# A change to a kernel

A Trainium2 kernel in raw Bass. Each change is traced through the code before it is run; then its result is given, and at the end why.

## The inputs

From the reference program:

~~~python
D_MODEL = 1024
BATCH = 1
SEQ = 256
DEPTH = 1
DEC_BATCH = 8
DEC_SEQ = 8
PAST_LEN = 2048
PAGE_SIZE = 128
D_CONV = D_MODEL // 2
CONV_WIDTH = 31
DN_HEADS = 4
DN_HEAD_DIM = 128
DN_WIDTH = DN_HEADS * DN_HEAD_DIM
SHORT_WIDTH = 4
DELTA_CHUNK = 64
N_EXPERTS = 32
TOP_K = 4
D_FF = D_MODEL
SWIGLU_LIMIT = 7.0
SWIGLU_ALPHA = 1.702
MOE_BLOCK = 128
EPS = 1e-6
D_IN = 2 * D_CONV + 4 * DN_WIDTH + 2 * DN_HEADS + 2 * D_MODEL
kernel_name = "hybrid_conformer_conv_gated_deltanet_moe_step"
_drawn_inputs = setup_inputs
def setup_inputs(seed: int = 0) -> dict:
    key = jax.random.key(seed)
    ks = jax.random.split(key, 32)
    f32 = jnp.float32
    def nrm(k, shape, scale):
        return jax.random.normal(k, shape, f32) * scale
    dt = jnp.exp(jax.random.uniform(ks[12], (DEPTH, DN_HEADS), f32)
                 * (np.log(0.1) - np.log(0.001)) + np.log(0.001))
    dt_bias = dt + jnp.log(-jnp.expm1(-dt))
    return {
        'x_prompt': nrm(ks[0], (BATCH, SEQ, D_MODEL), 1.0),
        'x_sample': nrm(ks[1], (DEC_BATCH, DEC_SEQ, D_MODEL), 1.0),
        'state_conv': nrm(ks[2], (DEPTH, DEC_BATCH, CONV_WIDTH - 1, D_CONV), 0.5),
        'state_short_conv': nrm(ks[3], (DEPTH, DEC_BATCH, SHORT_WIDTH - 1, 3 * DN_WIDTH), 1.0),
        'state_delta': nrm(ks[4], (DEPTH, DEC_BATCH, DN_HEADS, DN_HEAD_DIM, DN_HEAD_DIM), 0.05),
        'norm1_g': 1.0 + nrm(ks[5], (DEPTH, D_MODEL), 0.02),
        'w_in': nrm(ks[6], (DEPTH, D_MODEL, D_IN), D_MODEL ** -0.5),
        'conv_dw_w': nrm(ks[7], (DEPTH, CONV_WIDTH, D_CONV), CONV_WIDTH ** -0.5),
        'conv_dw_b': nrm(ks[8], (DEPTH, D_CONV), 0.02),
        'conv_ln_g': 1.0 + nrm(ks[9], (DEPTH, D_CONV), 0.02),
        'conv_ln_b': nrm(ks[10], (DEPTH, D_CONV), 0.02),
        'w_conv_out': nrm(ks[11], (DEPTH, D_CONV, D_MODEL), D_CONV ** -0.5),
        'short_conv_w': nrm(ks[13], (DEPTH, SHORT_WIDTH, 3 * DN_WIDTH), SHORT_WIDTH ** -0.5),
        'a_log': jnp.log(jax.random.uniform(ks[14], (DEPTH, DN_HEADS), f32, 1.0, 16.0)),
        'dt_bias': dt_bias,
        'delta_norm_g': 1.0 + nrm(ks[15], (DEPTH, DN_HEAD_DIM), 0.02),
        'w_delta_out': nrm(ks[16], (DEPTH, DN_WIDTH, D_MODEL), DN_WIDTH ** -0.5),
        'w_merge_out': nrm(ks[17], (DEPTH, D_MODEL, D_MODEL), D_MODEL ** -0.5),
        'norm2_g': 1.0 + nrm(ks[18], (DEPTH, D_MODEL), 0.02),
        'router_w': nrm(ks[19], (DEPTH, D_MODEL, N_EXPERTS), D_MODEL ** -0.5),
        'router_b': nrm(ks[20], (DEPTH, N_EXPERTS), 0.01),
        'w_gate_up': nrm(ks[21], (DEPTH, N_EXPERTS, D_MODEL, 2 * D_FF), D_MODEL ** -0.5),
        'b_gate_up': nrm(ks[22], (DEPTH, N_EXPERTS, 2 * D_FF), 0.01),
        'w_down': nrm(ks[23], (DEPTH, N_EXPERTS, D_FF, D_MODEL), D_FF ** -0.5),
        'b_down': nrm(ks[24], (DEPTH, N_EXPERTS, D_MODEL), 0.01),
        'final_norm_g': 1.0 + nrm(ks[25], (D_MODEL,), 0.02),
    }
def setup_inputs(seed=0):
    import zlib
    import numpy as np
    out = dict(_drawn_inputs(seed))
    spreads = {}
    factors = {'b_gate_up': 8.0, 'b_down': 8.0, 'final_norm_g': 2.796}
    for name, (base, spread) in spreads.items():
        noise = np.random.default_rng([zlib.crc32(name.encode()), seed]).standard_normal(out[name].shape)
        drawn = base * np.exp(spread * noise) if base else spread * noise
        out[name] = __import__('jax').numpy.asarray(drawn.astype(out[name].dtype))
    for name, factor in factors.items():
        out[name] = (out[name] * factor).astype(out[name].dtype)
    return out
~~~

## The kernel

This version passes the check below. Parts that the changes do not touch are left out, as marked.

~~~python
from contextlib import ExitStack
import numpy as np
import concourse.bass as bass
from concourse import mybir
ALU = mybir.AluOpType
ACT = mybir.ActivationFunctionType
F32 = mybir.dt.float32
I32 = mybir.dt.int32
U32 = mybir.dt.uint32
P = 128
D = 1024
KD = D // P
NP, NSEQ, TS = 256, 8, 8
NS = NSEQ * TS
N = NP + NS
TILES = [(0, 128), (128, 128), (256, 64)]
NT = len(TILES)
CW, SW = 31, 4
CC = 4
QC = 12
H = 4
E = 32
SLOTS = 64
LATE = 32
LATER = (N - SLOTS) // LATE
EPS = 1e-6
LIMIT, ALPHA = 7.0, 1.702
GATE0, VAL0, Q0, K0, V0, Z0, GA0, GB0, NCH = 0, 4, 8, 12, 16, 20, 24, 32, 40
RING = 4
CPW, CSW = CW - 1 + NP, CW - 1 + TS
SPW, SSW = SW - 1 + NP, SW - 1 + TS
CEXT, SEXT = CPW + NSEQ * CSW, SPW + NSEQ * SSW
LEVELS = 7
SAMPLE_LEVELS = 3
Q_SCALE = P ** -0.5
COMBINE_BANKS = [(6, 7), (4, 5), (6, 7)]
FRONT_STORES = [("cext_out", 16 * (1 + CC)), ("qext_out", 16 * (1 + NSEQ)), ("s_out", 32)]
PARAMS = [("g1", KD), ("g2", KD), ("dw_w", CC * CW), ("dw_b", CC), ("ln_g", CC), ("ln_b", CC),
          ("sc_w", QC * SW), ("dn_g", 1), ("a_log", H), ("dt_bias", H), ("router_b", E)]
CONSTS = [("ident", P), ("ones", P), ("incl", P), ("before", P), ("levels", LEVELS * P),
          ("incl_s", NS), ("same_s", NS), ("seq_s", NSEQ), ("iota", N), ("later", LATER)]
def offsets(fields):
    at, out = 0, {}
    for name, size in fields:
        out[name] = (at, size)
        at += size
    return out, at
PAR, NPAR = offsets(PARAMS)
CON, NCON = offsets(CONSTS)
# ... lines 50 to 52 left out
    def put(name, a):
        o, w = CON[name]
        c[:a.shape[0], o:o + w] = a
# ... lines 56 to 70 left out
    def __init__(self, sem, base=0):
        self.sem, self.base, self.n = sem, base, 0
    def done(self, instruction):
        instruction.then_inc(self.sem, 1)
        self.n += 1
    def wait(self, engine):
        engine.wait_ge(self.sem, self.base + self.n)
def hybrid_step(nc, xT, x_prompt, x_sample, w_main, w_ab, params, consts, conv_state, short_state,
# ... lines 79 to 81 left out
    with ExitStack() as ctx:
        made = {}
        def sem(name):
            if name not in made:
                made[name] = ctx.enter_context(nc.semaphore(name))
            return made[name]
        SIZE = 53200
        arena = ctx.enter_context(nc.sbuf_tensor("arena", [P, SIZE], F32))
        ps = ctx.enter_context(nc.psum_tensor("ps", [P, 8, 512], F32))
        def region(at, *shape):
            n = int(np.prod(shape))
            assert at + n <= SIZE, (at, shape)
            v = arena[:, at:at + n]
            if len(shape) == 1:
                return v
            names = "abcd"[:len(shape)]
            return v.rearrange(f"p ({' '.join(names)}) -> p {' '.join(names)}",
                               **{m: s for m, s in zip(names[1:], shape[1:])})
# ... lines 100 to 103 left out
        def take(*shape):
            r = region(at[0], *shape)
            at[0] += int(np.prod(shape))
            return r
# ... lines 108 to 114 left out
        late_at = at[0]
# ... lines 116 to 134 left out
        def rows(t):
            return slice(0, P) if t < 2 else slice(P - NS, P)
        def h2_of(t):
            return h2[:, t] if t < 2 else xs[rows(2), 2]
        e_at = 0
        wring = region(0, RING, KD, P)
        x_fm = region(4096, KD, N)
# ... lines 142 to 146 left out
        f = [15416]
        def early(*shape):
            r = region(f[0], *shape)
            f[0] += int(np.prod(shape))
            return r
        qext = early(QC, SEXT)
        qkv = early(QC, N)
        s0 = early(NSEQ * H, P)
        sgA, sgB = early(KD, N), early(KD, N)
        zs = early(H, N)
        mixed = early(KD, N)
        con = early(NCON)
        par = early(NPAR)
        wab = early(KD, 8)
        ab = early(NT, 8)
        gd = early(NT, H)
        beta = early(NT, H)
        t1, t2 = early(NT, H), early(NT, H)
        rb, rb_y, rb_t = early(N), early(N), early(N)
        qk_y = region(6656, KD, N)
        qk_t = region(late_at, KD, N)
        on_y = region(8960, H, N)
        on_t = region(0, H, N)
        sm = early(NT, 8)
        ekl = early(NT, H)
        assert f[0] <= base, f[0]
        wco = s0.rearrange("p a b -> p (a b)").rearrange("p (k n) -> p k n", k=CC)
        wdo = region(15416, H, D)
        dT = region(0, H, N)
        kbT = region(1280, H, N)
        kq = region(2560, 2, H, N)
        vbT = region(5120, H, N)
# ... lines 179 to 181 left out
        tI = region(10240, NT, H, P)
        tT = region(11776, NT, H, P)
        u_sb = region(13312, NT, H, P)
        kg, vb, mT, w_sb, vnew = (region(late_at + n * NT * H * P, NT, H, P) for n in range(5))
        w2T = region(late_at + 2 * NT * H * P, H, NS)
        s_p = region(14848, H, P)
        oT = region(1280, H, N)
        osq = region(7680, H, N)
        vm = region(10240, NSEQ, P)
        wm = region(0, KD, D)
        h2T = region(8192, KD, N)
        rw = region(10752, KD, E)
        bdn = region(11008, D)
        gmT = region(12032, N)
        logit = region(12352, NT, E)
        top = region(12448, NT, 8)
        topi = region(12472, NT, 8).bitcast(U32)
        topf = region(12496, NT, 8)
        hot = region(12520, E)
        mask = region(12640, NT, E)
        junk = region(13000, D)
        rsm = region(12552, 64)
        fg = region(0, D)
        yout = region(2048, NT, D)
        def cst(name, rows=P):
            o, w = CON[name]
            return con[0:rows, o:o + w]
        def prm(name):
            o, w = PAR[name]
            return par[:, o:o + w]
        ones, before, cid = cst("ones"), cst("before"), cst("ident")
# ... lines 213 to 218 left out
        def seqs(a):
            return a[:, NP:N].rearrange("p (s t) -> p s t", s=NSEQ)
        def heads(b, rows, n):
            return ps[0:rows, b, :].rearrange("p (h n) -> p h n", h=H)[:, :, 0:n]
        def over(a, rows, *shape):
            return a.to_broadcast([rows, *shape])
        def tok(t):
            return slice(TILES[t][0], TILES[t][0] + TILES[t][1])
        block = ctx.enter_context(nc.Block())
        @block.sync
        def _(sp):
            sp.dma_start(x_fm, xT).then_inc(sem("ld_xT"), 16)
            sp.dma_start(wab, w_ab).then_inc(sem("ld_ab"), 16)
            for j in range(RING):
                sp.dma_start(wring[:, j], w_main[j]).then_inc(sem(f"ld_w{j}"), 16)
            with sp.Fori(1, NCH // RING) as i:
                for j in range(RING):
                    sp.wait_ge(sem("u_mm"), i * RING + (j - RING + 1))
                    sp.dma_start(wring[:, j], w_main[bass.ds(i * RING + j, 1)].rearrange(
                        "o p k n -> (o p) k n")).then_inc(sem(f"ld_w{j}"), 16)
            sp.wait_ge(sem("short_done"), 1)
            sp.wait_ge(sem("qext_out"), 16 * (1 + NSEQ))
            sp.dma_start(wdo, w_delta_out.rearrange("(k p) n -> p k n", p=P)).then_inc(sem("ld_wdo"), 16)
            sp.wait_ge(sem("co_mm"), KD)
            sp.dma_start(s0, state_delta.rearrange("s h k v -> k (s h) v")).then_inc(sem("ld_s0"), 16)
            sp.wait_ge(sem("do_mm"), KD)
            sp.dma_start(wm, w_merge_out.rearrange("(k p) n -> p k n", p=P)).then_inc(sem("ld_wm"), 16)
            sp.dma_start(rw, router_w.rearrange("(k p) n -> p k n", p=P)).then_inc(sem("ld_rw"), 16)
            sp.dma_start(bdn[0:E], b_down).then_inc(sem("ld_rw"), 16)
            def load_gu(e, p):
                for r in range(KD // 2):
                    sp.dma_start(gu[p][:, 2 * r:2 * r + 2], w_gate_up[bass.ds(e, 1), 2 * r * P:2 * (r + 1) * P, :]
                                 .rearrange("o (k p) n -> p (o k) n", p=P)).then_inc(sem(f"ld_gu{p}_{r}"), 16)
            def load_dn(e):
                for r in range(2):
                    sp.dma_start(dn[:, 4 * r:4 * r + 4], w_down[bass.ds(e, 1), 4 * r * P:4 * (r + 1) * P, :]
                                 .rearrange("o (k p) n -> p (o k) n", p=P)).then_inc(sem(f"ld_dn{r}"), 16)
            sp.wait_ge(sem("routed"), 1)
            for name, value in FRONT_STORES:
                sp.wait_ge(sem(name), value)
            sp.dma_start(bg, b_gate_up).then_inc(sem("ld_bg"), 16)
            load_gu(0, 0)
            load_dn(0)
            load_gu(1, 1)
            blocks = sp.alloc_register("sp_blocks")
            sp.reg_mov(blocks, 0)
            def released(e):
                sp.wait_ge(sem("y_mm"), e + 1)
                later = sp.value_load(flags[0:1, bass.ds(e * LATER, 1)], min_val=0, max_val=1)
                with sp.If(later):
                    with sp.Fori(0, LATER) as b:
                        f = sp.value_load(flags[0:1, bass.ds(e * LATER + b, 1)], min_val=0, max_val=1)
                        with sp.If(f):
                            sp.reg_add(blocks, blocks, 1)
                    sp.wait_ge(sem("late_y_mm"), sp.snap(blocks))
                    sp.sem_inc(sem("late_released"), 1)
            with sp.Fori(0, E // 2 - 1) as i:
                for p in range(2):
                    released(2 * i + p)
                    load_dn(2 * i + (p + 1))
                    load_gu(2 * i + (p + 2), p)
            released(E - 2)
            load_dn(E - 1)
            released(E - 1)
            sp.dma_start(fg, final_g.rearrange("(o n) -> o n", o=1).to_broadcast([P, D])).then_inc(sem("ld_bg"), 16)
        @block.gpsimd
        def _(pool):
            pool.memset(cext[:, :, 0:CW - 1], 0.0).then_inc(sem("zeros"), 1)
            pool.memset(qext[:, :, 0:SW - 1], 0.0).then_inc(sem("zeros"), 1)
            for j in range(CC):
                pool.dma_start(cext_s[:, j, :, 0:CW - 1], conv_state[:, j]).then_inc(sem("ld_hist"), 16)
            for s in range(NSEQ):
                pool.dma_start(qext_s[:, :, s, 0:SW - 1], short_state[:, :, s]).then_inc(sem("ld_hist"), 16)
            pool.dma_start(xs[:, 0:2], x_prompt.rearrange("(t p) n -> p t n", p=P)).then_inc(sem("ld_x"), 16)
            pool.dma_start(xs[0:NS, 2], x_sample).then_inc(sem("ld_x"), 16)
            pool.dma_start(wco, w_conv_out.rearrange("(k p) n -> p k n", p=P)).then_inc(sem("ld_wco"), 16)
            pool.wait_ge(sem("glu"), 2 * CC)
            pool.wait_ge(sem("ld_hist"), 16 * (CC + NSEQ))
            pool.dma_start(conv_p, cext[:, :, CPW - (CW - 1):CPW]).then_inc(sem("cext_out"), 16)
            for j in range(CC):
                pool.dma_start(conv_s[:, j], cext_s[:, j, :, TS:]).then_inc(sem("cext_out"), 16)
            pool.wait_ge(sem("u_evac"), Z0)
            pool.dma_start(short_p, qext[:, :, SPW - (SW - 1):SPW]).then_inc(sem("qext_out"), 16)
            for s in range(NSEQ):
                pool.dma_start(short_s[:, :, s], qext_s[:, :, s, TS:]).then_inc(sem("qext_out"), 16)
            pool.wait_ge(sem("s_p_done"), 2)
            pool.dma_start(delta_p.rearrange("h k v -> k h v"), s_p).then_inc(sem("s_out"), 16)
            pool.wait_ge(sem("s_s_done"), H)
            pool.dma_start(delta_s.rearrange("s h k v -> k (s h) v"), s0).then_inc(sem("s_out"), 16)
            pool.wait_ge(sem("y_out"), NT)
            pool.dma_start(y_prompt.rearrange("(t p) n -> p t n", p=P), yout[:, 0:2]).then_inc(sem("y_stored"), 16)
            pool.dma_start(y_sample, yout[0:NS, 2]).then_inc(sem("y_stored"), 16)
            pool.wait_ge(sem("y_stored"), 32)
            for name, value in FRONT_STORES:
                pool.wait_ge(sem(name), value)
        @block.scalar
        def _(act):
            def root(y, v, count):
                act.wait_ge(sem("root_in"), count)
                act.activation(y, v, ACT.Sqrt).then_inc(sem("root_out"), 1)
            act.dma_start(con, consts).then_inc(sem("ld_con"), 16)
# ... lines 320 to 323 left out
            for k in range(KD):
                act.activation(mixed[:, k], x_fm[:, k], ACT.Square).then_inc(sem("x_squared"), 1)
            act.wait_ge(sem("ld_con"), 64)
            act.activation(prm("a_log"), prm("a_log"), ACT.Exp).then_inc(sem("decay_act"), 1)
            root(rb_y, rb, 1)
            act.wait_ge(sem("sp_in"), 1)
            act.activation(t2, t2, ACT.Exp, scale=-1.0).then_inc(sem("decay_act"), 1)
            act.wait_ge(sem("sp_in"), 2)
            act.activation(t2, t2, ACT.Ln).then_inc(sem("decay_act"), 1)
            act.activation(beta, ab[:, :, H:2 * H], ACT.Sigmoid).then_inc(sem("decay_act"), 1)
            act.wait_ge(sem("x_norm_mm"), 1)
            for c in range(NCH):
                act.wait_ge(sem("u_mm"), c + 1)
                src = ps[:, c % 4, 0:N]
                if c < VAL0:
                    act.activation(sg[:, c], src, ACT.Sigmoid).then_inc(sem("u_evac"), 1)
                elif c < Q0:
                    act.activation(csq[:, c - VAL0], src, ACT.Copy).then_inc(sem("u_evac"), 1)
                elif c < Z0:
                    act.activation(qext[:, c - Q0, SW - 1:SPW], src[:, 0:NP], ACT.Copy)
                    act.activation(qext_s[:, c - Q0, :, SW - 1:], seqs(src), ACT.Copy).then_inc(sem("u_evac"), 1)
                elif c < GA0:
                    act.activation(zs[:, c - Z0], src, ACT.Silu).then_inc(sem("u_evac"), 1)
                elif c < GB0:
                    act.activation(sgA[:, c - GA0], src, ACT.Sigmoid).then_inc(sem("u_evac"), 1)
                else:
                    act.activation(sgB[:, c - GB0], src, ACT.Sigmoid).then_inc(sem("u_evac"), 1)
            act.wait_ge(sem("c_centred"), 1)
            act.activation(csq, cacc, ACT.Square).then_inc(sem("c_squared"), 1)
            root(rb_y, rb, 2)
            act.wait_ge(sem("c_normed"), 1)
            for j in range(CC):
                act.activation(cacc[:, j], cacc[:, j], ACT.Silu, scale=prm("ln_g")[:, j:j + 1],
                               bias=prm("ln_b")[:, j:j + 1]).then_inc(sem("c_act"), 1)
            act.wait_ge(sem("short_done"), 1)
            act.activation(qkv, qkv, ACT.Silu).then_inc(sem("qkv_act"), 1)
            act.wait_ge(sem("qkv_act"), 1)
            act.activation(x_fm, qkv[:, 0:2 * H], ACT.Square).then_inc(sem("qkv_act"), 1)
            root(qk_y, x_fm, 3)
            for t in range(NT):
                n = TILES[t][1]
                act.wait_ge(sem("prep_mm"), t + 1)
                if t == 0:
                    act.wait_ge(sem("co_done"), 1)
                act.activation(eg[:, :, tok(t)], heads(0, P, n), ACT.Exp).then_inc(sem("eg_ready"), 1)
                act.wait_ge(sem("d_pre"), t + 1)
                act.activation(dT[0:n, :, tok(t)], dT[0:n, :, tok(t)], ACT.Exp).then_inc(sem("d_exp"), 1)
                act.wait_ge(sem("ekl_pre"), t + 1)
# ... lines 372 to 387 left out
            act.wait_ge(sem("o_mm"), 1)
            act.activation(oT[:, :, 0:P], heads(7, P, P), ACT.Copy).then_inc(sem("o_copied"), 1)
            act.wait_ge(sem("o_mm"), 2)
            act.activation(oT[:, :, P:2 * P], heads(7, P, P), ACT.Copy).then_inc(sem("o_copied"), 1)
            act.wait_ge(sem("x_mm"), 1)
            act.wait_ge(sem("w2_read"), 1)
            xv = ps[:, 2, :].rearrange("p (h s a t) -> p h s a t", h=H, s=NSEQ, a=2)
            for h in range(H):
                i = act.activation(oT[:, h, NP:].rearrange("p (s t) -> p s t", s=NSEQ), xv[:, h, :, 1], ACT.Copy)
                i.then_inc(sem("o_copied"), 1)
            act.wait_ge(sem("o_done"), 1)
            act.activation(osq, oT, ACT.Square).then_inc(sem("o_squared"), 1)
            root(on_y, osq, 4)
            act.wait_ge(sem("x2_done"), 2 * NT)
            for t in range(NT):
                n = TILES[t][1]
                if t:
                    act.wait_ge(sem("x2_ss"), t)
                act.activation(junk[0:n], xs[0:n, t], ACT.Square,
                               accum_out=stat[0:n, t:t + 1]).then_inc(sem("x2_ss"), 1)
            root(stat_y, stat, 5)
            for t in range(NT):
                n = TILES[t][1]
                act.wait_ge(sem("top_ready"), t + 1)
                r = rows(t)
# ... lines 413 to 419 left out
            with act.Fori(0, E // 2) as i:
                for p in range(2):
                    e = 2 * i + p
                    act.wait_ge(sem("clamped"), e + 1)
                    act.activation(actb, tmp, ACT.Sigmoid, scale=ALPHA).then_inc(sem("sig"), 1)
                    act.wait_ge(sem("x_gathered"), e + 2)
                    act.wait_ge(sem("xg_mm"), e + 1)
# ... lines 427 to 436 left out
                    with act.If(later):
                        with act.Fori(0, LATER) as b:
                            f = act.value_load(flags[0:1, bass.ds(e * LATER + b, 1)], min_val=0, max_val=1)
                            with act.If(f):
# ... lines 441 to 445 left out
                                act.activation(actb[0:2 * LATE], tmp[0:2 * LATE], ACT.Sigmoid,
                                               scale=ALPHA).then_inc(sem("late_sig"), 1)
                                act.wait_ge(sem("late_t_mm"), m + 1)
                                act.activation(actT[:, :, 0:2 * LATE], heads(1, P, 2 * LATE), ACT.Copy)
# ... lines 450 to 452 left out
                                act.reg_add(blocks, blocks, 1)
            act.wait_ge(sem("all_added"), 1)
            for t in range(NT):
                n = TILES[t][1]
                act.activation(yout[0:n, t], xs[0:n, t], ACT.Square,
                               accum_out=stat[0:n, t:t + 1]).then_inc(sem("x2_ss"), 1)
            root(stat_y, stat, 6)
        @block.tensor
        def _(pe):
            pe.wait_ge(sem("ld_con"), 64)
            for k in range(KD):
                pe.wait_ge(sem("x_squared"), k + 1)
                i = pe.matmul(ps[:, 4, 0:N], ones, mixed[:, k], start=(k == 0), stop=(k == KD - 1))
            i.then_inc(sem("x_norm_mm"), 1)
            pe.wait_ge(sem("h_ready"), KD)
            pe.wait_ge(sem("ld_ab"), 16)
            for t in range(NT):
                n = TILES[t][1]
                for k in range(KD):
                    i = pe.matmul(ps[0:n, 5, 8 * t:8 * t + 8], hT[:, k, tok(t)], wab[:, k],
                                  start=(k == 0), stop=(k == KD - 1))
            i.then_inc(sem("ab_mm"), 1)
            def project(j):
                for k in range(KD):
                    i = pe.matmul(ps[:, j, 0:N], wring[:, j, k], hT[:, k], start=(k == 0), stop=(k == KD - 1))
                i.then_inc(sem("u_mm"), 1)
# ... lines 479 to 492 left out
            for j in range(CC):
                i = pe.matmul(ps[:, 5, 0:N], ones, csq[:, j], start=(j == 0), stop=(j == CC - 1))
            i.then_inc(sem("c_sum_mm"), 1)
            pe.wait_ge(sem("c_act"), CC)
            pe.wait_ge(sem("ld_wco"), 16)
            for m in range(KD):
                if m >= 4:
                    pe.wait_ge(sem("co_evac"), m - 3)
                for k in range(CC):
                    i = pe.matmul(ps[:, m % 4, 0:N], wco[:, k, m * P:(m + 1) * P], cacc[:, k],
                                  start=(k == 0), stop=(k == CC - 1))
                i.then_inc(sem("co_mm"), 1)
            pe.wait_ge(sem("qkv_act"), 2)
            for c in range(2 * H):
                if c >= 2:
                    pe.wait_ge(sem("qk_ss"), c - 1)
                pe.matmul(ps[:, 4 + c % 2, 0:N], ones, x_fm[:, c], start=True, stop=True).then_inc(sem("qk_mm"), 1)
            pe.wait_ge(sem("qk_norm"), 2)
            pe.wait_ge(sem("g_ready"), 1)
            pe.wait_ge(sem("decay_act"), 4)
            pe.wait_ge(sem("co_evac"), KD)
            for t in range(NT):
                n = TILES[t][1]
                incl = cst("incl") if t < 2 else cst("incl_s", NS)
                same = ones if t < 2 else cst("same_s", NS)
                if t:
                    pe.wait_ge(sem("prep_read"), t)
                    pe.wait_ge(sem("vb_ready"), t)
                for h in range(H):
                    pe.matmul(heads(0, P, n)[:, h], over(gd[0:n, t, h:h + 1], n, P), incl, start=True, stop=True)
                    pe.matmul(heads(1, P, n)[:, h], over(beta[0:n, t, h:h + 1], n, P), cid[0:n, 0:n],
                              start=True, stop=True)
                    pe.transpose(heads(5, n, P)[:, h], kT[:, h, tok(t)], cid)
                pe.matmul(ps[0:n, 2, 0:H], incl, gd[0:n, t], start=True, stop=True)
                pe.matmul(ps[0:n, 2, H:2 * H], same, gd[0:n, t], start=True, stop=True).then_inc(sem("prep_mm"), 1)
                pe.wait_ge(sem("kb_ready"), t + 1)
                for h in range(H):
# ... lines 530 to 612 left out
            for h in range(H):
                i = pe.matmul(heads(5, P, NS)[:, h], vnew[0:NS, 2, h], scT[0:NS, h, tok(2)], start=True, stop=True)
            i.then_inc(sem("o_mm"), 1)
            pe.wait_ge(sem("o_copied"), 2)
            for h in range(H):
                pe.wait_ge(sem("vm_ready"), h + 1)
                if h:
                    pe.wait_ge(sem("s_s_done"), h)
                for c in range(2):
                    i = pe.matmul(ps[:, 6 + c, :], kg[0:NS, 2, h],
                                  vm[0:NS, 4 * c:4 * c + 4].rearrange("p s n -> p (s n)"), start=True, stop=True)
                i.then_inc(sem("vm_mm"), 1)
            pe.wait_ge(sem("o_squared"), 1)
            for h in range(H):
                i = pe.matmul(ps[:, h, 0:N], ones, osq[:, h], start=True, stop=True)
            i.then_inc(sem("on_mm"), 1)
            pe.wait_ge(sem("og_ready"), 1)
            pe.wait_ge(sem("ld_wdo"), 16)
            for m in range(KD):
                if m >= 4:
                    pe.wait_ge(sem("do_evac"), m - 3)
                elif m >= 2:
                    pe.wait_ge(sem("s_s_done"), H)
                for h in range(H):
                    i = pe.matmul(ps[:, 4 + m % 4, 0:N], wdo[:, h, m * P:(m + 1) * P], oT[:, h],
                                  start=(h == 0), stop=(h == H - 1))
                i.then_inc(sem("do_mm"), 1)
            pe.wait_ge(sem("do_evac"), KD)
            pe.wait_ge(sem("ld_wm"), 16)
            for t in range(NT):
                for c in range(2):
                    for k in range(KD):
                        i = pe.matmul(ps[0:TILES[t][1], 2 * t + c, :], mixed[:, k, tok(t)],
                                      wm[:, k, c * 512:(c + 1) * 512], start=(k == 0), stop=(k == KD - 1))
                    i.then_inc(sem("m_mm"), 1)
            pe.wait_ge(sem("h2_ready"), NT)
            for k in range(KD):
                if k >= 2:
                    pe.wait_ge(sem("h2_evac"), k - 1)
                for t in range(NT):
                    n = TILES[t][1]
                    i = pe.transpose(ps[:, 6 + k % 2, tok(t)], h2_of(t)[:, k * P:(k + 1) * P], ident[rows(t), rows(t)])
                i.then_inc(sem("h2_mm"), 1)
# ... lines 656 to 678 left out
            for t in range(NT):
                for c in range(2):
                    pe.matmul(ps[0:TILES[t][1], banks[t][c], :], gmT[0:E, tok(t)],
                              bdn[0:E, c * 512:(c + 1) * 512], start=True, stop=True).then_inc(sem("bd_mm"), 1)
            def gather(slots, ready, done, i):
                pe.wait_ge(ready, i)
                for t in range(NT):
                    for c in range(2):
                        m = pe.matmul(ps[slots * c:slots * (c + 1), 3, :], pk[rows(t), t, 0:slots],
                                      h2_of(t)[:, c * 512:(c + 1) * 512], start=(t == 0), stop=(t == NT - 1))
                m.then_inc(done, 1)
            def turn(out, rows_in):
                n = rows_in.shape[0]
                if n == P:
                    return pe.transpose(out, rows_in, ident)
                return pe.matmul(out, rows_in, ident[0:n, 0:n], start=True, stop=True)
            def turn_x(slots, ready, done, i):
                pe.wait_ge(ready, i)
                for j in range(4):
                    m = turn(ps[:, 3, j * 2 * slots:(j + 1) * 2 * slots], xt[0:2 * slots, j * P:(j + 1) * P])
                m.then_inc(done, 1)
            def up(slots, outs, tokens, s, w, waits, done):
                for q in range(4):
                    pe.matmul(outs[q], s[:, q, 0:slots], bg, start=True, stop=False)
                for k in range(KD):
                    if waits is not None and k % 2 == 0:
                        pe.wait_ge(waits[k // 2][0], waits[k // 2][1])
                    for q in range(4):
                        m = pe.matmul(outs[q], tokens[:, k % 4, k // 4], w[:, k, q * 512:(q + 1) * 512],
                                      start=False, stop=(k == KD - 1))
                m.then_inc(done, 1)
            def down(slots, arrived, ready, done, i):
                pe.wait_ge(ready, i)
                for k in range(KD):
                    if arrived is not None and k % 4 == 0:
                        pe.wait_ge(sem(f"ld_dn{k // 4}"), arrived)
                    for c in range(2):
                        a = (k // 4) * slots
                        m = pe.matmul(ps[slots * c:slots * (c + 1), 2, :], actT[:, k % 4, a:a + slots],
                                      dn[:, k, c * 512:(c + 1) * 512], start=(k == 0), stop=(k == KD - 1))
                m.then_inc(done, 1)
            def combine(t, g, y, done):
                for c in range(2):
                    m = pe.matmul(ps[0:TILES[t][1], COMBINE_BANKS[t][c], :], g(c)[:, tok(t)], y(c), start=True, stop=True)
                m.then_inc(done, 1)
# ... lines 724 to 786 left out
        def _(dve):
            step = Steps(sem("vector_step"))
            def link(instruction):
                step.done(instruction)
                step.wait(dve)
            tt, ts, stt, cp = dve.tensor_tensor, dve.tensor_scalar, dve.scalar_tensor_tensor, dve.tensor_copy
            def root(y, v, temp, count):
                dve.wait_ge(sem("root_out"), count)
                link(dve.reciprocal(y, y))
                link(tt(temp, y, y, ALU.mult))
                link(stt(out=temp, in0=temp, scalar=-0.5, in1=v, op0=ALU.mult, op1=ALU.mult))
                link(stt(out=y, in0=temp, scalar=1.5, in1=y, op0=ALU.add, op1=ALU.mult))
            step.done(dve.memset(ab, 0.0))
            step.wait(dve)
            dve.wait_ge(sem("ld_con"), 64)
            link(cp(g2, prm("g2")))
            dve.wait_ge(sem("x_norm_mm"), 1)
            ts(rb, ps[:, 4, 0:N], 1.0 / D, EPS, ALU.mult, ALU.add).then_inc(sem("root_in"), 1)
            root(rb_y, rb, rb_t, 1)
            for k in range(KD):
                stt(out=hT[:, k], in0=x_fm[:, k], scalar=prm("g1")[:, k:k + 1], in1=rb_y,
                    op0=ALU.mult, op1=ALU.mult).then_inc(sem("h_ready"), 1)
            dve.wait_ge(sem("ab_mm"), 1)
            step.done(cp(ab[:, 0:2], ps[:, 5, 0:16].rearrange("p (t n) -> p t n", t=2)))
            link(cp(ab[0:NS, 2], ps[0:NS, 5, 16:24]))
            link(tt(t1, ab[:, :, 0:H], over(prm("dt_bias").unsqueeze(1), P, NT, H), ALU.add))
            stt(out=t2, in0=t1, scalar=-1.0, in1=t1, op0=ALU.mult, op1=ALU.max).then_inc(sem("sp_in"), 1)
            dve.wait_ge(sem("decay_act"), 2)
            ts(t2, t2, 1.0, None, ALU.add).then_inc(sem("sp_in"), 1)
            dve.wait_ge(sem("decay_act"), 3)
            link(stt(out=t1, in0=t1, scalar=0.0, in1=t2, op0=ALU.max, op1=ALU.add))
# ... lines 818 to 856 left out
            dve.wait_ge(sem("c_sum_mm"), 1)
            link(ts(rb, ps[:, 4, 0:N], 1.0 / (CC * P), None, ALU.mult))
            tt(cacc, cacc, over(rb.unsqueeze(1), P, CC, N), ALU.subtract).then_inc(sem("c_centred"), 1)
            dve.wait_ge(sem("c_sum_mm"), 2)
            dve.wait_ge(sem("c_centred"), 1)
            ts(rb, ps[:, 5, 0:N], 1.0 / (CC * P), EPS, ALU.mult, ALU.add).then_inc(sem("root_in"), 1)
            root(rb_y, rb, rb_t, 2)
            tt(cacc, cacc, over(rb_y.unsqueeze(1), P, CC, N), ALU.mult).then_inc(sem("c_normed"), 1)
            for m in range(KD):
                dve.wait_ge(sem("co_mm"), m + 1)
                tt(mixed[:, m], ps[:, m % 4, 0:N], sgA[:, m], ALU.mult).then_inc(sem("co_evac"), 1)
            dve.wait_ge(sem("qkv_act"), 1)
            for c in range(2 * H):
                dve.wait_ge(sem("qk_mm"), c + 1)
                ts(x_fm[:, c], ps[:, 4 + c % 2, 0:N], EPS, None, ALU.add).then_inc(sem("qk_ss"), 1)
            dve.wait_ge(sem("qk_ss"), 2 * H)
            dve.memset(rb, 0.0).then_inc(sem("root_in"), 1)
            root(qk_y, x_fm, qk_t, 3)
            for a in range(2):
                stt(out=qkv[:, a * H:(a + 1) * H], in0=qkv[:, a * H:(a + 1) * H], scalar=(Q_SCALE, 1.0)[a],
                    in1=qk_y[:, a * H:(a + 1) * H], op0=ALU.mult, op1=ALU.mult).then_inc(sem("qk_norm"), 1)
            dve.wait_ge(sem("qk_norm"), 2)
            dve.wait_ge(sem("cext_out"), 16 * (1 + CC))
            dve.memset(stat, 0.0).then_inc(sem("co_done"), 1)
            for t in range(NT):
                n = TILES[t][1]
                dve.wait_ge(sem("prep_mm"), t + 1)
                tt(kbT[:, :, tok(t)], heads(1, P, n), kT[:, :, tok(t)], ALU.mult).then_inc(sem("kb1"), 1)
                step.done(cp(sm[0:n, t], ps[0:n, 2, 0:8]))
                tt(vbT[:, :, tok(t)], heads(1, P, n), vT[:, :, tok(t)], ALU.mult).then_inc(sem("kb_ready"), 1)
                step.wait(dve)
                dve.wait_ge(sem("eg_ready"), t + 1)
                for h in range(H):
                    i = ts(dT[0:n, h, tok(t)], heads(0, n, n)[:, h], sm[0:n, t, h:h + 1], 0.0,
                           ALU.subtract, ALU.min)
                    if h < H - 1:
# ... lines 893 to 931 left out
            dve.wait_ge(sem("s_mm"), 1)
            cp(s_p, heads(0, P, P)).then_inc(sem("s_p_done"), 1)
            dve.wait_ge(sem("ks_mm"), 1)
            tt(w_sb[:, 1], vb[:, 1], heads(1, P, P), ALU.subtract).then_inc(sem("w_ready"), 1)
# ... lines 936 to 951 left out
            dve.wait_ge(sem("x_mm"), 2)
            cp(w_sb[0:NS, 2], heads(3, NS, P)).then_inc(sem("w_ready"), 1)
            dve.wait_ge(sem("v_mm"), 3)
            cp(vnew[0:NS, 2], heads(4, NS, P)).then_inc(sem("v_ready"), 1)
            dve.wait_ge(sem("v_ready"), 3)
            dve.wait_ge(sem("inv_t2"), SAMPLE_LEVELS - 1)
            dve.wait_ge(sem("inv_t1"), LEVELS - 1)
            s0v = s0.rearrange("p (s h) n -> p h s n", h=H)
            for h in range(H):
                if h:
                    dve.wait_ge(sem("vm_mm"), h)
                tt(vm[0:NS], over(vnew[0:NS, 2, h].unsqueeze(1), NS, NSEQ, P),
                   over(cst("seq_s", NS).unsqueeze(2), NS, NSEQ, P), ALU.mult).then_inc(sem("vm_ready"), 1)
                last = eg[:, h, NP + TS - 1:N:TS]
                link(tt(s0v[:, h], s0v[:, h], over(last.unsqueeze(2), P, NSEQ, P), ALU.mult))
                dve.wait_ge(sem("vm_mm"), h + 1)
                for c in range(2):
                    i = tt(s0v[:, h, 4 * c:4 * c + 4], s0v[:, h, 4 * c:4 * c + 4],
                           ps[:, 6 + c, :].rearrange("p (s n) -> p s n", s=4), ALU.add)
                    if c == 0:
                        step.done(i)
                i.then_inc(sem("s_s_done"), 1)
            dve.wait_ge(sem("o_mm"), 3)
            dve.wait_ge(sem("o_copied"), 2 + H)
            tt(oT[:, :, NP:], oT[:, :, NP:], heads(5, P, NS), ALU.add).then_inc(sem("o_done"), 1)
            dve.wait_ge(sem("on_mm"), 1)
            ts(osq, ps[:, 0:H, 0:N], 1.0 / P, EPS, ALU.mult, ALU.add).then_inc(sem("root_in"), 1)
            root(on_y, osq, on_t, 4)
            dve.wait_ge(sem("o_done"), 1)
            link(tt(oT, oT, on_y, ALU.mult))
            stt(out=oT, in0=oT, scalar=prm("dn_g"), in1=zs, op0=ALU.mult, op1=ALU.mult).then_inc(sem("og_ready"), 1)
            for m in range(KD):
                dve.wait_ge(sem("do_mm"), m + 1)
                link(tt(rb, ps[:, 4 + m % 4, 0:N], sgB[:, m], ALU.mult))
                tt(mixed[:, m], mixed[:, m], rb, ALU.add).then_inc(sem("do_evac"), 1)
                dve.wait_ge(sem("do_evac"), m + 1)
            dve.wait_ge(sem("ld_x"), 32)
            for t in range(NT):
                n = TILES[t][1]
                for c in range(2):
                    dve.wait_ge(sem("m_mm"), 2 * t + c + 1)
                    tt(xs[0:n, t, c * 512:(c + 1) * 512], xs[0:n, t, c * 512:(c + 1) * 512],
                       ps[0:n, 2 * t + c, :], ALU.add).then_inc(sem("x2_done"), 1)
            dve.wait_ge(sem("x2_ss"), NT)
            ts(stat, stat, 1.0 / D, EPS, ALU.mult, ALU.add).then_inc(sem("root_in"), 1)
            root(stat_y, stat, stat_t, 5)
            for t in range(NT):
                n = TILES[t][1]
                ts(h2_of(t), xs[0:n, t], stat_y[0:n, t:t + 1], None, ALU.mult).then_inc(sem("h2_ready"), 1)
            for k in range(KD):
                dve.wait_ge(sem("h2_mm"), k + 1)
                ts(h2T[:, k], ps[:, 6 + k % 2, 0:N], g2[:, k:k + 1], None, ALU.mult).then_inc(sem("h2_evac"), 1)
            dve.wait_ge(sem("ld_con"), 64)
            step.done(dve.memset(pos, -1.0))
# ... lines 1006 to 1056 left out
            def place(e, iot, slots, ready):
                for t in range(NT):
                    i = ts(pk[rows(t), t, 0:slots], iot(rows(t)), pos[rows(t), t, bass.ds(e, 1)], None, ALU.is_equal)
                    i.then_inc(sem("place_step") if t < NT - 1 else ready, 1)
            def weigh(e, out, iot):
                for t in range(NT):
                    i = ts(out(t), iot(rows(t)), pos[rows(t), t, bass.ds(e, 1)],
                           gates[rows(t), t, bass.ds(e, 1)], ALU.is_equal, ALU.mult)
                    i.then_inc(sem("place_step"), 1)
            def select(e, p):
                cp(sel[p], over(ident_on[:, bass.ds(e * 4, 4)].unsqueeze(2), P, 4, SLOTS)).then_inc(sem("sel_ready"), 1)
            def move_x(out, slots, mm, ready, i):
                dve.wait_ge(mm, i)
                src = ps[:, 3, 0:8 * slots].rearrange("p (j c s) -> p j c s", j=4, c=2)
                g = g2.rearrange("p (c j) -> p j c", c=2)
                for c in range(2):
                    i = tt(out[:, :, c], src[:, :, c], over(g[:, :, c].unsqueeze(2), P, 4, slots), ALU.mult)
                    i.then_inc(sem("place_step") if c == 0 else ready, 1)
            def clamp(n, gate, mm, clamped, i):
                dve.wait_ge(mm, i + 1)
                ts(tmp[0:n], gate, LIMIT, None, ALU.min).then_inc(clamped, 1)
            def swiglu(n, upper, sig, ready, chain, i):
                dve.wait_ge(sig, i + 1)
                tt(tmp[0:n], tmp[0:n], actb[0:n], ALU.mult).then_inc(chain, 1)
                dve.wait_ge(chain, 2 * i + 1)
                ts(actb[0:n], upper, -LIMIT, LIMIT, ALU.max, ALU.min).then_inc(chain, 1)
                dve.wait_ge(chain, 2 * i + 2)
                stt(out=actb[0:n], in0=actb[0:n], scalar=1.0, in1=tmp[0:n], op0=ALU.add, op1=ALU.mult).then_inc(ready, 1)
            def add(t, mm, done, i):
                n = TILES[t][1]
                dve.wait_ge(mm, NT * i + (t + 1))
                for c in range(2):
                    part = xs[0:n, t, c * 512:(c + 1) * 512]
                    tt(part, part, ps[0:n, COMBINE_BANKS[t][c], :], ALU.add).then_inc(done, 1)
# ... lines 1091 to 1133 left out
            dve.wait_ge(sem("x2_ss"), 2 * NT)
            ts(stat, stat, 1.0 / D, EPS, ALU.mult, ALU.add).then_inc(sem("root_in"), 1)
            root(stat_y, stat, stat_t, 6)
            for t in range(NT):
# ... lines 1138 to 1140 left out
INS = [("xT", (P, KD, N)), ("x_prompt", (NP, D)), ("x_sample", (NS, D)),
# ... lines 1142 to 1146 left out
OUTS = [("y_prompt", (NP, D)), ("y_sample", (NS, D)), ("conv_p", (P, CC, CW - 1)),
# ... lines 1148 to 1150 left out
    def chunks(a):
        return a.reshape(a.shape[0] // P, P, *a.shape[1:]).swapaxes(0, 1)
# ... lines 1153 to 1176 left out
def kernel(**inputs):
# ... lines 1178 to 1182 left out
    for name, shape in INS:
# ... lines 1184 to 1186 left out
        args.append(nc.dram_tensor(f"in_{name}", shape, F32, kind="ExternalInput").ap())
    for name, shape in OUTS:
        args.append(nc.dram_tensor(f"out_{name}", shape, F32, kind="ExternalOutput").ap())
    hybrid_step(nc, *args)
    r = run_bass_kernel_spmd(nc, [arrays], core_ids=[0]).results[0]
    y_p, y_s, conv_p, short_p, delta_p, conv_s, short_s, delta_s = (r[f"out_{name}"] for name, _ in OUTS)
    def rows(a, lead):
        a = a.reshape(P, a.shape[1], lead, a.shape[-1])
        return np.ascontiguousarray(a.transpose(2, 3, 1, 0).reshape(1, lead, a.shape[-1], -1))
# ... lines 1196 to 1199 left out
~~~

## The check

Each version is built for the chip and then run in the instruction-level simulator with its race detector on. The run must end, and the outputs must be finite and agree with the reference within bounds. A version can fail by a data race, a semaphore race, a deadlock, NaN or inf, wrong values, a read of memory that it has not written, or a refusal by the build. The simulator fills memory that was never written with NaN and refuses most reads of bytes that still belong to an earlier tile. The race detector takes semaphore waits and drains, with what follows from them, as order. Queue order serves between TensorE's matmuls and transposes, except in the row-tile case below; on another engine it does not order a compute instruction's write after an earlier compute instruction's read, whatever the distance. It also counts as data races, when nothing orders them, two engines on one PSUM bank and 32-partition quadrant, reads included; two matmuls from different row tiles of one tiling mode into one bank and quadrant; and two Pool instructions in which different Q7 cores both read or both write the same 16 partitions, the cores being counted from each operand's start partition. A wait on an engine's compute instruction covers its earlier compute instructions. Most reads of SBUF or PSUM bytes last written under another tensor's name are refused, padding included.

## Change 1, to the kernel above

~~~diff
--- before.py
+++ after.py
@@ -163,10 +163,7 @@
         beta = early(NT, H)
         t1, t2 = early(NT, H), early(NT, H)
         rb, rb_y, rb_t = early(N), early(N), early(N)
-        qk_y = region(6656, KD, N)
-        qk_t = region(late_at, KD, N)
-        on_y = region(8960, H, N)
-        on_t = region(0, H, N)
+        head_ss, head_y, head_t = early(NT, 2 * H), early(NT, 2 * H), early(NT, 2 * H)
         sm = early(NT, 8)
         ekl = early(NT, H)
         assert f[0] <= base, f[0]
@@ -188,10 +185,10 @@
         oT = region(1280, H, N)
         osq = region(7680, H, N)
         vm = region(10240, NSEQ, P)
-        wm = region(0, KD, D)
-        h2T = region(8192, KD, N)
-        rw = region(10752, KD, E)
-        bdn = region(11008, D)
+        wm = [region(2560 + k * D, D) for k in range(5)] + [region(11776 + k * D, D) for k in range(3)]
+        h2T = region(0, KD, N)
+        rw = region(14848, KD, E)
+        bdn = region(10240, D)
         gmT = region(12032, N)
         logit = region(12352, NT, E)
         top = region(12448, NT, 8)
@@ -241,8 +238,11 @@
             sp.dma_start(wdo, w_delta_out.rearrange("(k p) n -> p k n", p=P)).then_inc(sem("ld_wdo"), 16)
             sp.wait_ge(sem("co_mm"), KD)
             sp.dma_start(s0, state_delta.rearrange("s h k v -> k (s h) v")).then_inc(sem("ld_s0"), 16)
-            sp.wait_ge(sem("do_mm"), KD)
-            sp.dma_start(wm, w_merge_out.rearrange("(k p) n -> p k n", p=P)).then_inc(sem("ld_wm"), 16)
+            sp.wait_ge(sem("o_done"), 1)
+            sp.wait_ge(sem("s_out"), 16)
+            w_merge = w_merge_out.rearrange("(k p) n -> p k n", p=P)
+            sp.dma_start(region(2560, 5, D), w_merge[:, 0:5]).then_inc(sem("ld_wm"), 16)
+            sp.dma_start(region(11776, 3, D), w_merge[:, 5:8]).then_inc(sem("ld_wm"), 16)
             sp.dma_start(rw, router_w.rearrange("(k p) n -> p k n", p=P)).then_inc(sem("ld_rw"), 16)
             sp.dma_start(bdn[0:E], b_down).then_inc(sem("ld_rw"), 16)
             def load_gu(e, p):
@@ -359,7 +359,7 @@
             act.activation(qkv, qkv, ACT.Silu).then_inc(sem("qkv_act"), 1)
             act.wait_ge(sem("qkv_act"), 1)
             act.activation(x_fm, qkv[:, 0:2 * H], ACT.Square).then_inc(sem("qkv_act"), 1)
-            root(qk_y, x_fm, 3)
+            root(head_y, head_ss, 3)
             for t in range(NT):
                 n = TILES[t][1]
                 act.wait_ge(sem("prep_mm"), t + 1)
@@ -397,7 +397,7 @@
                 i.then_inc(sem("o_copied"), 1)
             act.wait_ge(sem("o_done"), 1)
             act.activation(osq, oT, ACT.Square).then_inc(sem("o_squared"), 1)
-            root(on_y, osq, 4)
+            root(head_y, head_ss, 4)
             act.wait_ge(sem("x2_done"), 2 * NT)
             for t in range(NT):
                 n = TILES[t][1]
@@ -459,6 +459,20 @@
             root(stat_y, stat, 6)
         @block.tensor
         def _(pe):
+            def head_squares(count, squares, bank, done):
+                for t in range(NT):
+                    for h in range(count):
+                        c = 2 * H * t + h
+                        i = pe.matmul(ps[0:TILES[t][1], bank, c:c + 1], squares[:, h, tok(t)], ones[:, 0:1],
+                                      start=True, stop=True)
+                i.then_inc(done, 1)
+            def spread_heads(first, end, done):
+                for h in range(first, end):
+                    for t in range(NT):
+                        n = TILES[t][1]
+                        i = pe.matmul(ps[:, h, tok(t)], over(head_y[0:n, t, h:h + 1], n, P), cid[0:n, 0:n],
+                                      start=True, stop=True)
+                i.then_inc(done, 1)
             pe.wait_ge(sem("ld_con"), 64)
             for k in range(KD):
                 pe.wait_ge(sem("x_squared"), k + 1)
@@ -503,10 +517,11 @@
                                   start=(k == 0), stop=(k == CC - 1))
                 i.then_inc(sem("co_mm"), 1)
             pe.wait_ge(sem("qkv_act"), 2)
-            for c in range(2 * H):
-                if c >= 2:
-                    pe.wait_ge(sem("qk_ss"), c - 1)
-                pe.matmul(ps[:, 4 + c % 2, 0:N], ones, x_fm[:, c], start=True, stop=True).then_inc(sem("qk_mm"), 1)
+            head_squares(2 * H, x_fm, 4, sem("qk_mm"))
+            pe.wait_ge(sem("head_root"), 1)
+            pe.wait_ge(sem("co_evac"), KD)
+            spread_heads(0, H, sem("qk_mm"))
+            spread_heads(H, 2 * H, sem("qk_mm"))
             pe.wait_ge(sem("qk_norm"), 2)
             pe.wait_ge(sem("g_ready"), 1)
             pe.wait_ge(sem("decay_act"), 4)
@@ -623,9 +638,9 @@
                                   vm[0:NS, 4 * c:4 * c + 4].rearrange("p s n -> p (s n)"), start=True, stop=True)
                 i.then_inc(sem("vm_mm"), 1)
             pe.wait_ge(sem("o_squared"), 1)
-            for h in range(H):
-                i = pe.matmul(ps[:, h, 0:N], ones, osq[:, h], start=True, stop=True)
-            i.then_inc(sem("on_mm"), 1)
+            head_squares(H, osq, 0, sem("on_mm"))
+            pe.wait_ge(sem("head_root"), 2)
+            spread_heads(0, H, sem("on_mm"))
             pe.wait_ge(sem("og_ready"), 1)
             pe.wait_ge(sem("ld_wdo"), 16)
             for m in range(KD):
@@ -638,12 +653,12 @@
                                   start=(h == 0), stop=(h == H - 1))
                 i.then_inc(sem("do_mm"), 1)
             pe.wait_ge(sem("do_evac"), KD)
-            pe.wait_ge(sem("ld_wm"), 16)
+            pe.wait_ge(sem("ld_wm"), 32)
             for t in range(NT):
                 for c in range(2):
                     for k in range(KD):
                         i = pe.matmul(ps[0:TILES[t][1], 2 * t + c, :], mixed[:, k, tok(t)],
-                                      wm[:, k, c * 512:(c + 1) * 512], start=(k == 0), stop=(k == KD - 1))
+                                      wm[k][:, c * 512:(c + 1) * 512], start=(k == 0), stop=(k == KD - 1))
                     i.then_inc(sem("m_mm"), 1)
             pe.wait_ge(sem("h2_ready"), NT)
             for k in range(KD):
@@ -796,7 +811,15 @@
                 link(tt(temp, y, y, ALU.mult))
                 link(stt(out=temp, in0=temp, scalar=-0.5, in1=v, op0=ALU.mult, op1=ALU.mult))
                 link(stt(out=y, in0=temp, scalar=1.5, in1=y, op0=ALU.add, op1=ALU.mult))
+            def head_sums(n, bank, scale):
+                for r, t in ((P, slice(0, 2)), (NS, slice(2, 3))):
+                    src = ps[0:r, bank, 2 * H * t.start:2 * H * t.stop].rearrange("p (t n) -> p t n", n=2 * H)
+                    i = ts(head_ss[0:r, t, 0:n], src[:, :, 0:n], scale, EPS, ALU.mult, ALU.add)
+                    if r == P:
+                        step.done(i)
+                i.then_inc(sem("root_in"), 1)
             step.done(dve.memset(ab, 0.0))
+            step.done(dve.memset(head_ss, 1.0))
             step.wait(dve)
             dve.wait_ge(sem("ld_con"), 64)
             link(cp(g2, prm("g2")))
@@ -866,15 +889,14 @@
                 dve.wait_ge(sem("co_mm"), m + 1)
                 tt(mixed[:, m], ps[:, m % 4, 0:N], sgA[:, m], ALU.mult).then_inc(sem("co_evac"), 1)
             dve.wait_ge(sem("qkv_act"), 1)
-            for c in range(2 * H):
-                dve.wait_ge(sem("qk_mm"), c + 1)
-                ts(x_fm[:, c], ps[:, 4 + c % 2, 0:N], EPS, None, ALU.add).then_inc(sem("qk_ss"), 1)
-            dve.wait_ge(sem("qk_ss"), 2 * H)
-            dve.memset(rb, 0.0).then_inc(sem("root_in"), 1)
-            root(qk_y, x_fm, qk_t, 3)
+            dve.wait_ge(sem("qk_mm"), 1)
+            head_sums(2 * H, 4, 1.0)
+            root(head_y, head_ss, head_t, 3)
+            dve.memset(rb, 0.0).then_inc(sem("head_root"), 1)
             for a in range(2):
+                dve.wait_ge(sem("qk_mm"), a + 2)
                 stt(out=qkv[:, a * H:(a + 1) * H], in0=qkv[:, a * H:(a + 1) * H], scalar=(Q_SCALE, 1.0)[a],
-                    in1=qk_y[:, a * H:(a + 1) * H], op0=ALU.mult, op1=ALU.mult).then_inc(sem("qk_norm"), 1)
+                    in1=ps[:, a * H:(a + 1) * H, 0:N], op0=ALU.mult, op1=ALU.mult).then_inc(sem("qk_norm"), 1)
             dve.wait_ge(sem("qk_norm"), 2)
             dve.wait_ge(sem("cext_out"), 16 * (1 + CC))
             dve.memset(stat, 0.0).then_inc(sem("co_done"), 1)
@@ -975,11 +997,13 @@
             dve.wait_ge(sem("o_copied"), 2 + H)
             tt(oT[:, :, NP:], oT[:, :, NP:], heads(5, P, NS), ALU.add).then_inc(sem("o_done"), 1)
             dve.wait_ge(sem("on_mm"), 1)
-            ts(osq, ps[:, 0:H, 0:N], 1.0 / P, EPS, ALU.mult, ALU.add).then_inc(sem("root_in"), 1)
-            root(on_y, osq, on_t, 4)
+            head_sums(H, 0, 1.0 / P)
+            root(head_y, head_ss, head_t, 4)
+            dve.memset(rb, 0.0).then_inc(sem("head_root"), 1)
             dve.wait_ge(sem("o_done"), 1)
-            link(tt(oT, oT, on_y, ALU.mult))
-            stt(out=oT, in0=oT, scalar=prm("dn_g"), in1=zs, op0=ALU.mult, op1=ALU.mult).then_inc(sem("og_ready"), 1)
+            link(stt(out=oT, in0=oT, scalar=prm("dn_g"), in1=zs, op0=ALU.mult, op1=ALU.mult))
+            dve.wait_ge(sem("on_mm"), 2)
+            tt(oT, oT, ps[:, 0:H, 0:N], ALU.mult).then_inc(sem("og_ready"), 1)
             for m in range(KD):
                 dve.wait_ge(sem("do_mm"), m + 1)
                 link(tt(rb, ps[:, 4 + m % 4, 0:N], sgB[:, m], ALU.mult))
~~~

### Trace

1. The hunks in order.
 - Layout: `qk_y`, `qk_t`, `on_y`, `on_t` go; `head_ss`, `head_y`, `head_t` (24 floats each) come. `wm` becomes eight views at 2560..7680 and 11776..14848, `h2T` 0..2560, `rw` 14848..15104, `bdn` 10240..11264.
 - Sync: the `do_mm` wait is replaced by `o_done` >= 1 and `s_out` >= 16; two `ld_wm` loads.
 - Scalar: roots 3 and 4 use `head_y`, `head_ss`.
 - Tensor: `head_squares`, `spread_heads`; bank 4 then 0..7 for q/k, bank 0 then 0..3 for the output; `ld_wm` 32; `wm[k]`.
 - Vector: `head_sums`, a memset of `head_ss`, semaphore `head_root`; `qk_ss` goes.

2. Do the head sums have the right shape? `head_squares` computes `squares[:, h, tok(t)]` transposed times `ones[:, 0:1]`, so [n, 1] at column 8t+h. For t=0, h=0 that is column 0; t=1, h=3 column 11; t=2, h=7 column 23, on 64 rows. Every matmul has `start=True` and nothing accumulates, so the bank-wide clearing of bits, which the Trainium skill's PSUM page describes, loses nothing. `head_sums` reads columns 0..15 on 128 rows and 16..23 on 64. With `count` H it takes only `0:4` of each group, all written. Correct.

3. Is unwritten memory read by `Sqrt` of the whole `head_ss`? Rows 64..127 of t=2 are never written by `head_sums`, but `dve.memset(head_ss, 1.0)` covers them, closed by `step.wait`. In round 4 columns 4..7 keep the finite positive q/k sums. `head_y` and `head_t` are written whole. No NaN.

4. Is the root ordered? The first `head_sums` op carries `vector_step`, the second `root_in`; a wait on the second covers the first. `root_in` goes 1, 2, 3, 4, 5, 6 as before. After the `link` chain the `rb` memset increments `head_root`, so PE at `head_root` >= 1 sees finished `head_y`. In round 4 ACT rewrites `head_y` only after `root_in` 4, after DVE passed `on_mm` 1, which follows the first spreads on PE. Closed.

5. `spread_heads`: lhsT is `head_y[0:n,t,h:h+1]` broadcast to [n, 128], rhs is identity [n, n], giving [128, n] with column j equal to token j's factor. For h=7, t=2 it fills bank 7 columns 256..319. The operand form is that of `over(gd...)` and starts at partition 0. K=64 and K=128 both start at row 0, so no two row tiles of one mode meet.

6. PSUM conflicts. Bank 4 is read by `head_sums` before `head_root` 1 and rewritten after. Banks 0..3 wait on `co_evac` KD. `qk_mm` counts 1, 2, 3; a=0 waits 2 and reads banks 0..3 while PE writes 4..7, and a=1 waits 3. Each `stt` has one PSUM input. PE reuses the banks after `qk_norm` 2. In the second round bank 0 is read before `head_root` 2; `on_mm` counts 1, 2; `do_mm` uses banks 4..7 after `og_ready`. Any users of banks 6 and 7 in lines 479 to 492 are left out. Nothing printed conflicts.

7. In-place `oT`: could the `dn_g`, `zs` product overwrite it while ACT squares it? DVE waited on `on_mm` 1, and PE on `o_squared`. It is linked before the multiply by banks 0..3. The `rb` memset is covered by that link before the `do_mm` loop rewrites `rb`. Closed.

8. The earlier `wm` load. At `o_done` 1, DVE has passed `o_mm` 3 and `vm_mm` 4; PE has finished its reads of the old matrices, `vm` among them, so 2560..7680, 11776..14848 and `bdn` are dead. `osq` (7680..8960) and `oT` (1280..2560) are still live and outside. `ld_wm` waits for the total of 32. `h2T`, `junk` (13000..14024) and `gmT` are written after the merge matmuls. Some names in this space lie in left-out lines 179 to 181.

9. `rw` at 14848..15104 lies on `s_p` (14848..15360), which Pool's store to `delta_p` still reads. The only guard is `sp.wait_ge(sem("s_out"), 16)`. Which increments can meet it? Pool runs:
 - `wait_ge(sem("s_p_done"), 2)`, store `s_p`, `s_out` +16;
 - `wait_ge(sem("s_s_done"), H)`, store `s0`, `s_out` +16.
 No wait for the first store stands between the two.

10. Could the second store be unissued while SP waits? SP first waits for `o_done`, which DVE raises after its loop of four `s_s_done` increments. By then `s_s_done` is 4 and Pool may have issued the second store. Both can be in flight with `s_out` at 0. The Trainium skill's DMA page says the engines finish independently, each posting +1, that DMAs are not ordered among themselves, and that two in-flight DMAs on one semaphore let a lower threshold pass early. For example, 9 from the first and 7 from the second make 16, or all 16 from the second.

11. Does another line order the first store before the second is issued? The printed `s_out` waits are this one and those through `FRONT_STORES`, value 32, which come later and take the total. `s_s_done` follows `vm_mm` and DVE work, none of which waits for the `delta_p` store. So the wait for 16 is ambiguous, and the `rw` load behind it is not ordered after the read of `s_p`. Of the other shared counters, `ld_x` 32, `ld_con` 64 and `ld_wm` 32 wait for totals.

12. No cycle appears: `o_done` and both stores need nothing from SP's merge load. The space growth is 72 floats; `base` is left out.

13. Weighing: the arithmetic, the banks and the roots hold. The one fault is the partial wait on `s_out`, present in the order structure on every schedule. It should be reported as a semaphore race, since increments of either store can meet the wait; the possible overwrite of `s_p` by `rw` is its consequence and ranks behind it.

Verdict before the run: it fails with a semaphore race (chance of passing: 8 in 100).

### Result

The version failed with a semaphore race.

~~~text
SemaphoreRace: SP (I-110) waits for semaphore $113 s_out >= 16, which can be met by Pool (I-445) (incremented it to 16) and also by Pool (I-447) (incremented it to 32): on hardware the wait may pass after either.
~~~

## Trying a fix

Steps 9 to 11 found this. SP (I-110) is the wait for `s_out` >= 16; Pool (I-445) and Pool (I-447) are the `s_p` and `s0` stores. The second store's increments must follow the first's 16, so Pool needs a wait between them, keeping the total of 32.

~~~diff
--- before.py
+++ after.py
@@ -305,4 +305,5 @@
             pool.dma_start(delta_p.rearrange("h k v -> k h v"), s_p).then_inc(sem("s_out"), 16)
             pool.wait_ge(sem("s_s_done"), H)
+            pool.wait_ge(sem("s_out"), 16)
             pool.dma_start(delta_s.rearrange("s h k v -> k (s h) v"), s0).then_inc(sem("s_out"), 16)
             pool.wait_ge(sem("y_out"), NT)
~~~

With Pool's wait, `s_out` can reach 16 only through the `s_p` store, and the later 16 are ordered after those, so SP's wait is unambiguous and `rw` follows the read of `s_p`. `FRONT_STORES` still sees 32. No deadlock arises, because the first store needs nothing from the second. The remaining risk is a hidden overlap of the moved regions with names in left-out lines, which seems small. Chance of passing: 88 in 100.

The patched version passed the check.

The run confirms that the added wait removes the ambiguity and that no other fault shows in the check; the patched version was not run on a chip. It cures the fault with more order than needed: the `s0` store now starts only after the `s_p` store has landed, so their overlap is lost. "The second store's increments must follow the first's 16" and "Pool needs a wait between them" are too strong: a semaphore of its own for the `s_p` store would also do, with the waits on `s_out` changed to match.

## Why change 1 failed

For a wait for at least a count, an increment that it did not count is safe when it is ordered after the wait or after the increments that the wait counted. The second store's increments were ordered after neither. In the kernel before the change the printed waits on `s_out` took the total through `FRONT_STORES`, where the order of the two stores does not matter.

A chip could be harmed. The Trainium skill's DMA page says sixteen engines finish independently and a lower threshold on a shared semaphore can pass early. The load of `rw` could then overwrite `s_p` before it is stored. Harm on a chip is not run.

The trace in hindsight. Steps 9 to 11 decided it and hold. The mixed count of 9 and 7 fits the DMA page, and the message shows the whole-increment form. The ranges in step 8 recount correctly: 2560 + 5·1024 = 7680, 11776 + 3·1024 = 14848, 10240 + 1024 = 11264. Steps 6, 8 and 12 leaned on left-out lines (banks 6 and 7, lines 179 to 181, `base`). The patched version keeps the head sums, banks and regions, so the check found no fault in those there; a chip run of them is not run.

To carry over. When a wait on a semaphore that several instructions raise takes less than the total, check that every increment it does not count is ordered after the wait or after the increments it counts. If one is not, give the awaited DMA its own semaphore, for example, or, at the cost of their overlap, wait for it before the next one is issued.
